# S5 input layer: the shared RMS norm gains a step-major token order, and the input projection reads contiguous token blocks

A Trainium2 kernel in raw Bass, reviewed for correctness before it was run.

## The reference

~~~python
import math
import jax
import jax.numpy as jnp
from jax import lax
import numpy as np
D_MODEL = 1024
BATCH = 1
SEQ = 1024
DEPTH = 2
DEC_BATCH = 8
DEC_SEQ = 4
PAST_LEN = 4096
PAGE_SIZE = 128
N_MIXERS = 2
N_ATTN_LAYERS = (DEPTH + 1) // 2
N_SSM_LAYERS = DEPTH // 2
N_HEADS = 8
Q_LORA = 384
KV_LORA = 256
QK_NOPE = 64
QK_ROPE = 32
QK_HEAD = QK_NOPE + QK_ROPE
V_HEAD = 64
ROPE_THETA = 10000.0
Q_BLOCK = 128
D_SSM = D_MODEL
SSM_GROUP = 16
N_GROUPS = D_SSM // SSM_GROUP
SSM_STATE = 64
DT_MIN = 0.001
DT_MAX = 0.1
D_FF = 2816
CONV_W = 3
NORM_EPS = 1e-6
kernel_name = 'mla_s5_convffn_hybrid_step'
def rmsnorm(x, g):
    xf = x.astype(jnp.float32)
    y = xf * lax.rsqrt(jnp.mean(xf * xf, axis=-1, keepdims=True) + NORM_EPS)
    return (y * g.astype(jnp.float32)).astype(x.dtype)
def rope_tables(pos):
    inv = ROPE_THETA ** (-jnp.arange(QK_ROPE // 2, dtype=jnp.float32) * (2.0 / QK_ROPE))
    ang = pos.astype(jnp.float32)[:, None] * inv[None, :]
    return jnp.cos(ang), jnp.sin(ang)
def apply_rope(x, cos, sin):
    half = x.shape[-1] // 2
    xf = x.astype(jnp.float32)
    x1, x2 = xf[..., :half], xf[..., half:]
    return jnp.concatenate([x1 * cos - x2 * sin, x2 * cos + x1 * sin], axis=-1).astype(x.dtype)
def mla_queries_latents(h, pos, w_in, g_qlat, w_q_up, g_kvlat, g_qn):
    proj = h @ w_in
    cq = proj[..., :Q_LORA]
    ckv = proj[..., Q_LORA:Q_LORA + KV_LORA]
    kpe = proj[..., Q_LORA + KV_LORA:]
    q = (rmsnorm(cq, g_qlat) @ w_q_up).reshape(h.shape[:-1] + (N_HEADS, QK_HEAD))
    cos, sin = rope_tables(pos)
    q = jnp.concatenate([q[..., :QK_NOPE],
                         apply_rope(q[..., QK_NOPE:], cos[:, None, :], sin[:, None, :])], axis=-1)
    q = rmsnorm(q, g_qn)
    return q, rmsnorm(ckv, g_kvlat), apply_rope(kpe, cos, sin)
def mla_keys_values(ckv, kpe, w_kv_up, g_kn):
    kv = (ckv @ w_kv_up).reshape(ckv.shape[:-1] + (N_HEADS, QK_NOPE + V_HEAD))
    k_nope, v = kv[..., :QK_NOPE], kv[..., QK_NOPE:]
    k_pe = jnp.broadcast_to(kpe[..., None, :].astype(k_nope.dtype), k_nope.shape[:-1] + (QK_ROPE,))
    k = rmsnorm(jnp.concatenate([k_nope, k_pe], axis=-1), g_kn)
    return k, v
def causal_attend(q, k, v, q_pos, k_pos):
    s = jnp.einsum('...qhd,...khd->...hqk', q, k).astype(jnp.float32) * (QK_HEAD ** -0.5)
    mask = k_pos[None, :] <= q_pos[:, None]
    s = jnp.where(mask, s, jnp.finfo(jnp.float32).min)
    p = jax.nn.softmax(s, axis=-1).astype(v.dtype)
    return jnp.einsum('...hqk,...khd->...qhd', p, v)
def mla_prompt(h, proj_w, kv_w, w_out):
    b, s, _ = h.shape
    pos = jnp.arange(s)
    q, ckv, kpe = mla_queries_latents(h, pos, *proj_w)
    k, v = mla_keys_values(ckv, kpe, *kv_w)
    nb = s // Q_BLOCK
    qb = jnp.moveaxis(q.reshape(b, nb, Q_BLOCK, N_HEADS, QK_HEAD), 1, 0)
    pb = pos.reshape(nb, Q_BLOCK)
    ob = lax.map(lambda a: causal_attend(a[0], k, v, a[1], pos), (qb, pb))
    o = jnp.moveaxis(ob, 0, 1).reshape(b, s, N_HEADS * V_HEAD)
    return o @ w_out, ckv, kpe
def mla_sample(h, ckv_pool, kpe_pool, page_table, proj_w, kv_w, w_out):
    b, t, _ = h.shape
    past = page_table.shape[1] * PAGE_SIZE
    q_pos = past + jnp.arange(t)
    k_pos = jnp.arange(past + t)
    q, ckv, kpe = mla_queries_latents(h, q_pos, *proj_w)
    def one_sequence(a):
        pt, q1, c1, r1 = a
        c_all = jnp.concatenate([ckv_pool[pt].reshape(past, KV_LORA).astype(c1.dtype), c1], axis=0)
        r_all = jnp.concatenate([kpe_pool[pt].reshape(past, QK_ROPE).astype(r1.dtype), r1], axis=0)
        k, v = mla_keys_values(c_all, r_all, *kv_w)
        return causal_attend(q1, k, v, q_pos, k_pos)
    o = lax.map(one_sequence, (page_table, q, ckv, kpe)).reshape(b, t, N_HEADS * V_HEAD)
    return o @ w_out, ckv, kpe
def s5_mixer(h, s0_re, s0_im, w_in, log_dt, a_re, a_im, b_re, b_im, c_re, c_im, d_skip, w_out):
    f32 = jnp.float32
    bsz, t, _ = h.shape
    u = (h @ w_in).astype(f32).reshape(bsz, t, N_GROUPS, SSM_GROUP)
    dt = jnp.exp(log_dt.astype(f32))
    ar = a_re.astype(f32)
    ai = a_im.astype(f32)
    mag = jnp.exp(ar * dt)
    lr = mag * jnp.cos(ai * dt)
    li = mag * jnp.sin(ai * dt)
    den = ar * ar + ai * ai
    cr = ((lr - 1.0) * ar + li * ai) / den
    ci = (li * ar - (lr - 1.0) * ai) / den
    br = b_re.astype(f32)
    bi = b_im.astype(f32)
    bbr = cr[..., None] * br - ci[..., None] * bi
    bbi = cr[..., None] * bi + ci[..., None] * br
    xr = jnp.einsum('btgc,gpc->btgp', u, bbr)
    xi = jnp.einsum('btgc,gpc->btgp', u, bbi)
    s0r = s0_re.astype(f32)
    s0i = s0_im.astype(f32)
    xr = xr.at[:, 0].add(lr * s0r - li * s0i)
    xi = xi.at[:, 0].add(lr * s0i + li * s0r)
    a_r = jnp.broadcast_to(lr, xr.shape)
    a_i = jnp.broadcast_to(li, xi.shape)
    def combine(e1, e2):
        a1r, a1i, b1r, b1i = e1
        a2r, a2i, b2r, b2i = e2
        return (a1r * a2r - a1i * a2i, a1r * a2i + a1i * a2r,
                a2r * b1r - a2i * b1i + b2r, a2r * b1i + a2i * b1r + b2i)
    _, _, sr, si = lax.associative_scan(combine, (a_r, a_i, xr, xi), axis=1)
    y = (jnp.einsum('gcp,btgp->btgc', c_re.astype(f32), sr)
         - jnp.einsum('gcp,btgp->btgc', c_im.astype(f32), si)
         + d_skip.astype(f32).reshape(N_GROUPS, SSM_GROUP) * u)
    y = jax.nn.gelu(y.reshape(bsz, t, D_SSM)).astype(h.dtype)
    g = y @ w_out
    out = g[..., :D_MODEL] * jax.nn.sigmoid(g[..., D_MODEL:])
    return out, sr[:, -1].astype(s0_re.dtype), si[:, -1].astype(s0_im.dtype)
def conv_ffn(h, prev, w_up, conv_w, conv_b, w_down):
    u = h @ w_up
    t = u.shape[1]
    xp = jnp.concatenate([prev.astype(u.dtype), u], axis=1)
    c = conv_b
    for j in range(CONV_W):
        c = c + conv_w[j] * xp[:, j:j + t]
    val, gate = c[..., :D_FF], c[..., D_FF:]
    return (jax.nn.silu(gate) * val) @ w_down, xp[:, t:]
def setup_inputs(seed: int = 0) -> dict:
    key = jax.random.key(seed)
    ks = iter(jax.random.split(key, 48))
    f32 = jnp.float32
    def nrm(shape, scale):
        return scale * jax.random.normal(next(ks), shape, f32)
    def gain(shape):
        return 1.0 + 0.05 * jax.random.normal(next(ks), shape, f32)
    n_pages = PAST_LEN // PAGE_SIZE
    n_used = DEC_BATCH * n_pages
    n_pool = n_used + max(1, n_used // 4)
    na, ns = N_ATTN_LAYERS, N_SSM_LAYERS
    x_prompt = nrm((BATCH, SEQ, D_MODEL), 1.0)
    x_sample = nrm((DEC_BATCH, DEC_SEQ, D_MODEL), 1.0)
    cache_ckv = nrm((na, n_pool, PAGE_SIZE, KV_LORA), 1.0)
    cache_kpe = nrm((na, n_pool, PAGE_SIZE, QK_ROPE), 1.0)
    state_ssm_re = nrm((ns, DEC_BATCH, N_GROUPS, SSM_STATE), 0.5)
    state_ssm_im = nrm((ns, DEC_BATCH, N_GROUPS, SSM_STATE), 0.5)
    state_conv = nrm((DEPTH, DEC_BATCH, CONV_W - 1, 2 * D_FF), 1.0)
    page_table = jax.random.permutation(next(ks), n_pool)[:n_used].reshape(DEC_BATCH, n_pages).astype(jnp.int32)
    attn_norm = gain((na, D_MODEL))
    attn_w_in = nrm((na, D_MODEL, Q_LORA + KV_LORA + QK_ROPE), D_MODEL ** -0.5)
    attn_q_lat_norm = gain((na, Q_LORA))
    attn_w_q_up = nrm((na, Q_LORA, N_HEADS * QK_HEAD), Q_LORA ** -0.5)
    attn_kv_lat_norm = gain((na, KV_LORA))
    attn_w_kv_up = nrm((na, KV_LORA, N_HEADS * (QK_NOPE + V_HEAD)), KV_LORA ** -0.5)
    attn_q_norm = gain((na, QK_HEAD))
    attn_k_norm = gain((na, QK_HEAD))
    attn_w_out = nrm((na, N_HEADS * V_HEAD, D_MODEL), (N_HEADS * V_HEAD) ** -0.5)
    ssm_norm = gain((ns, D_MODEL))
    ssm_w_in = nrm((ns, D_MODEL, D_SSM), D_MODEL ** -0.5)
    ssm_log_dt = jax.random.uniform(next(ks), (ns, N_GROUPS, SSM_STATE), f32,
                                    minval=math.log(DT_MIN), maxval=math.log(DT_MAX))
    ssm_a_re = -0.5 + nrm((ns, N_GROUPS, SSM_STATE), 0.01)
    ssm_a_im = math.pi * jnp.arange(SSM_STATE, dtype=f32) + nrm((ns, N_GROUPS, SSM_STATE), 0.01)
    ssm_b_re = nrm((ns, N_GROUPS, SSM_STATE, SSM_GROUP), (2 * SSM_GROUP) ** -0.5)
    ssm_b_im = nrm((ns, N_GROUPS, SSM_STATE, SSM_GROUP), (2 * SSM_GROUP) ** -0.5)
    ssm_c_re = nrm((ns, N_GROUPS, SSM_GROUP, SSM_STATE), SSM_STATE ** -0.5)
    ssm_c_im = nrm((ns, N_GROUPS, SSM_GROUP, SSM_STATE), SSM_STATE ** -0.5)
    ssm_d = nrm((ns, D_SSM), 1.0)
    ssm_w_out = nrm((ns, D_SSM, 2 * D_MODEL), D_SSM ** -0.5)
    ffn_norm = gain((DEPTH, D_MODEL))
    ffn_w_up = nrm((DEPTH, D_MODEL, 2 * D_FF), D_MODEL ** -0.5)
    ffn_conv_w = nrm((DEPTH, CONV_W, 2 * D_FF), CONV_W ** -0.5)
    ffn_conv_b = nrm((DEPTH, 2 * D_FF), 0.01)
    ffn_w_down = nrm((DEPTH, D_FF, D_MODEL), D_FF ** -0.5)
    return {
        'x_prompt': x_prompt, 'x_sample': x_sample,
        'cache_ckv': cache_ckv, 'cache_kpe': cache_kpe,
        'state_ssm_re': state_ssm_re, 'state_ssm_im': state_ssm_im,
        'state_conv': state_conv, 'page_table': page_table,
        'attn_norm': attn_norm, 'attn_w_in': attn_w_in, 'attn_q_lat_norm': attn_q_lat_norm,
        'attn_w_q_up': attn_w_q_up, 'attn_kv_lat_norm': attn_kv_lat_norm, 'attn_w_kv_up': attn_w_kv_up,
        'attn_q_norm': attn_q_norm, 'attn_k_norm': attn_k_norm, 'attn_w_out': attn_w_out,
        'ssm_norm': ssm_norm, 'ssm_w_in': ssm_w_in, 'ssm_log_dt': ssm_log_dt,
        'ssm_a_re': ssm_a_re, 'ssm_a_im': ssm_a_im, 'ssm_b_re': ssm_b_re, 'ssm_b_im': ssm_b_im,
        'ssm_c_re': ssm_c_re, 'ssm_c_im': ssm_c_im, 'ssm_d': ssm_d, 'ssm_w_out': ssm_w_out,
        'ffn_norm': ffn_norm, 'ffn_w_up': ffn_w_up, 'ffn_conv_w': ffn_conv_w,
        'ffn_conv_b': ffn_conv_b, 'ffn_w_down': ffn_w_down,
    }
def reference(x_prompt, x_sample, cache_ckv, cache_kpe, state_ssm_re, state_ssm_im, state_conv, page_table,
              attn_norm, attn_w_in, attn_q_lat_norm, attn_w_q_up, attn_kv_lat_norm, attn_w_kv_up,
              attn_q_norm, attn_k_norm, attn_w_out,
              ssm_norm, ssm_w_in, ssm_log_dt, ssm_a_re, ssm_a_im, ssm_b_re, ssm_b_im,
              ssm_c_re, ssm_c_im, ssm_d, ssm_w_out,
              ffn_norm, ffn_w_up, ffn_conv_w, ffn_conv_b, ffn_w_down):
    xp, xs = x_prompt, x_sample
    bp = xp.shape[0]
    conv_zero = jnp.zeros((bp, CONV_W - 1, 2 * D_FF), xp.dtype)
    ssm_zero = jnp.zeros((bp, N_GROUPS, SSM_STATE), jnp.float32)
    ckv_p, kpe_p, ckv_s, kpe_s = [], [], [], []
    sre_p, sim_p, sre_s, sim_s = [], [], [], []
    conv_p, conv_s = [], []
    for i in range(DEPTH):
        j = i // N_MIXERS
        if i % N_MIXERS == 0:
            proj_w = (attn_w_in[j], attn_q_lat_norm[j], attn_w_q_up[j], attn_kv_lat_norm[j], attn_q_norm[j])
            kv_w = (attn_w_kv_up[j], attn_k_norm[j])
            mp, c_p, r_p = mla_prompt(rmsnorm(xp, attn_norm[j]), proj_w, kv_w, attn_w_out[j])
            ms, c_s, r_s = mla_sample(rmsnorm(xs, attn_norm[j]), cache_ckv[j], cache_kpe[j], page_table,
                                      proj_w, kv_w, attn_w_out[j])
            ckv_p.append(c_p)
            kpe_p.append(r_p)
            ckv_s.append(c_s)
            kpe_s.append(r_s)
        else:
            ssm_w = (ssm_w_in[j], ssm_log_dt[j], ssm_a_re[j], ssm_a_im[j], ssm_b_re[j], ssm_b_im[j],
                     ssm_c_re[j], ssm_c_im[j], ssm_d[j], ssm_w_out[j])
            mp, r_p, i_p = s5_mixer(rmsnorm(xp, ssm_norm[j]), ssm_zero, ssm_zero, *ssm_w)
            ms, r_s, i_s = s5_mixer(rmsnorm(xs, ssm_norm[j]), state_ssm_re[j], state_ssm_im[j], *ssm_w)
            sre_p.append(r_p)
            sim_p.append(i_p)
            sre_s.append(r_s)
            sim_s.append(i_s)
        xp = xp + mp
        xs = xs + ms
        ffn_w = (ffn_w_up[i], ffn_conv_w[i], ffn_conv_b[i], ffn_w_down[i])
        fp, cv_p = conv_ffn(rmsnorm(xp, ffn_norm[i]), conv_zero, *ffn_w)
        fs, cv_s = conv_ffn(rmsnorm(xs, ffn_norm[i]), state_conv[i], *ffn_w)
        conv_p.append(cv_p)
        conv_s.append(cv_s)
        xp = xp + fp
        xs = xs + fs
    return (xp, xs,
            jnp.stack(ckv_p), jnp.stack(kpe_p), jnp.stack(sre_p), jnp.stack(sim_p), jnp.stack(conv_p),
            jnp.stack(ckv_s), jnp.stack(kpe_s), jnp.stack(sre_s), jnp.stack(sim_s), jnp.stack(conv_s))
_drawn_inputs = setup_inputs
def setup_inputs(seed=0):
    import zlib
    import numpy as np
    out = dict(_drawn_inputs(seed))
    spreads = {}
    factors = {'cache_kpe': 3.773,
     'attn_q_lat_norm': 7.87,
     'attn_q_norm': 7.988,
     'attn_k_norm': 8.0,
     'ssm_a_re': 4.056,
     'ffn_conv_b': 5.606}
    for name, (base, spread) in spreads.items():
        noise = np.random.default_rng([zlib.crc32(name.encode()), seed]).standard_normal(out[name].shape)
        drawn = base * np.exp(spread * noise) if base else spread * noise
        out[name] = jnp.asarray(drawn.astype(out[name].dtype))
    for name, factor in factors.items():
        out[name] = (out[name] * factor).astype(out[name].dtype)
    return out
~~~

## The kernel before

This version passed the check below.

Parts that the change does not touch are left out, as marked.

~~~python
from contextlib import ExitStack
import numpy as np
import concourse.bass as bass
from concourse import mybir
F32 = mybir.dt.float32
F32R = mybir.dt.float32r
I32 = mybir.dt.int32
ACT = mybir.ActivationFunctionType
ALU = mybir.AluOpType
AXX = mybir.AxisListType.X
P = 128
DM, KT = 1024, 8
TP, NSEQ, NDEC = 1024, 8, 4
TS = NSEQ * NDEC
T = TP + TS
CH = 352
NCH = T // CH
EPS = 1e-6
H, QL, KVL, NOPE, ROPE, VH = 8, 384, 256, 64, 32, 64
QKH = NOPE + ROPE
PROJ = QL + KVL + ROPE
SCALE = float(QKH) ** -0.5
PAST, PAGE = 4096, 128
NPAGE = PAST // PAGE
NEG = -1.0e30
NB = TP // P + 1
# ... lines 27 to 40 left out
def project(nc, io, resid, consts, keep):
    ident = consts["ident"]
    qT, kT, v_all, qT_s, kT_s, c_new = (keep[n] for n in ("qT", "kT", "v_all", "qT_s", "kT_s", "c_new"))
    with ExitStack() as ctx:
        def sb(name, shape, dt=F32):
            return ctx.enter_context(nc.sbuf_tensor("pj_" + name, shape, dt))
        def ps(name, shape):
            return ctx.enter_context(nc.psum_tensor("pj_" + name, shape, F32))
        def sem(name):
            return ctx.enter_context(nc.semaphore("pj_" + name))
# ... lines 51 to 149 left out
        def _(pool):
            pool.wait_ge(wts_in, 16 * 6)
            pool.wait_ge(wq_in, 16)
            for k in range(QL // P):
                nc.gpsimd.tensor_scalar(w_q[:, k, :], w_q[:, k, :], g_q[:, k:k + 1], None, ALU.mult).then_inc(wq_scaled, 1)
            nc.gpsimd.tensor_tensor(g_qk[:, 2:3], g_qk[:, 0:1], g_qk[:, 1:2], ALU.mult).then_inc(wq_scaled, 1)
            def step(b):
                n = rows_of(b)
                pool.wait_ge(x_kept, b + 1)
                nc.gpsimd.tensor_copy(resid[:, :, cols(b)], xT[:, :, 0:n]).then_inc(x_stored, 1)
            staged(pool, step, 0, NB - 1, NB)
        @block.tensor
        def _(pe):
# ... lines 163 to 201 left out
            def keys_values(b):
# ... lines 203 to 210 left out
                mm.then_inc(kv_done, 1)
            def turn_heads(b, first, done):
                n = rows_of(b)
                for h in range(H):
                    mm = nc.tensor.transpose(turn[0:QKH, h, 0:n], qk[0:n, first + h, :], ident[0:n, 0:n])
                mm.then_inc(done, 1)
            def step(i):
# ... lines 218 to 221 left out
                if in_range(i, 2, NB):
                    pe.wait_ge(h_done, i - 1)
                    wait_at_least(pe, k_kept, i - 2)
                    pe.wait_ge(l_kept, i if in_range(i, 1, NB) else i - 1)
                    turn_heads(i - 2, 0, q_turned)
                if in_range(i, 1, NB):
# ... lines 228 to 325 left out
        def _(dve):
            dve.wait_ge(wts_in, 16 * 6)
            def scale_rows():
                for k in range(KT):
                    if k % (KT // 2) == 0:
                        dve.wait_ge(w_in_in[k // (KT // 2)], 16)
                    nc.vector.tensor_scalar(w_in[:, k, :], w_in[:, k, :], g_x[:, k:k + 1], None, ALU.mult).then_inc(w_scaled, 1)
            def block_scale(b):
                n = rows_of(b)
                dve.wait_ge(x_sq, b + 1)
                wait_at_least(dve, x_sd, b)
                nc.vector.tensor_scalar(stat[0:n, 1:2], stat[0:n, 0:1], 1.0 / DM, EPS, ALU.mult, ALU.add).then_inc(x_ms, 1)
            def block_inverse(b):
                n = rows_of(b)
                dve.wait_ge(x_sd, b + 1)
                wait_at_least(dve, pj_kept, b)
                nc.vector.reciprocal(stat[0:n, 3:4], stat[0:n, 2:3]).then_inc(x_rs, 1)
            def norm_latents(b):
                n = rows_of(b)
                dve.wait_ge(l_sq, b + 1)
                nc.vector.tensor_scalar(stat[0:n, 6:8], stat[0:n, 4:6], EPS, None, ALU.add).then_inc(l_ms, 1)
                dve.wait_ge(l_sd, b + 1)
                nc.vector.reciprocal(stat[0:n, 10:12], stat[0:n, 8:10])
# ... lines 349 to 370 left out
            def norm_heads(b):
# ... lines 372 to 390 left out
                dve.drain()
                nc.vector.tensor_scalar(stat_qk[0:n, 0, :], stat_qk[0:n, 2, :], EPS, None, ALU.add).then_inc(h_ms, 1)
            def scale_heads(b):
                n = rows_of(b)
# ... lines 395 to 397 left out
                nc.vector.tensor_tensor(qk[0:n, :, :], qk[0:n, :, :],
                                        stat_qk[0:n, 2, :].unsqueeze(2).to_broadcast([n, 2 * H, QKH]), ALU.mult).then_inc(h_done, 1)
            def step(i):
                if in_range(i, 1, NB):
# ... lines 402 to 420 left out
def make_constants(nc, ctx):
    ident = ctx.enter_context(nc.sbuf_tensor("ident", [P, P], F32))
    ones = ctx.enter_context(nc.sbuf_tensor("ones", [P, P], F32))
    cleared = ctx.enter_context(nc.semaphore("consts_cleared"))
# ... lines 425 to 433 left out
def attend_prompt(nc, consts, keep, o_all):
    ident, qT, kT, v_all = consts["ident"], keep["qT"], keep["kT"], keep["v_all"]
    NQ = TP // P
    with ExitStack() as ctx:
        def sb(name, shape, dt=F32):
            return ctx.enter_context(nc.sbuf_tensor("pa_" + name, shape, dt))
        def sem(name):
            return ctx.enter_context(nc.semaphore("pa_" + name))
# ... lines 442 to 448 left out
        scores = ctx.enter_context(nc.psum_tensor("pa_scores", [P, 2, TP], F32))
        turn = ctx.enter_context(nc.psum_tensor("pa_turn", [P, 2, 4, P], F32))
        out = ctx.enter_context(nc.psum_tensor("pa_out", [P, 2, 512], F32))
# ... lines 452 to 464 left out
        GT = sum(len(g) for g in groups)
# ... lines 466 to 481 left out
        def _(pe):
# ... lines 483 to 504 left out
            def values(h, i):
# ... lines 506 to 514 left out
                mm.then_inc(o_done, 1)
            def head(h, half, first):
                for i in range(NQ):
                    score(h, half, i)
# ... lines 519 to 531 left out
        def _(dve):
            dve.wait_ge(mask_made, 1)
            def row_top(h, i):
# ... lines 535 to 540 left out
                dve.drain()
                nc.vector.tensor_scalar(top[:, i % 2:i % 2 + 1], top[:, 2 + i % 2:3 + i % 2], -SCALE, None, ALU.mult).then_inc(top_done, 1)
            def keep_probsT(h, i):
                n = h * NQ + i
# ... lines 545 to 552 left out
            def keep_out(h, i):
                n = h * NQ + i
                dve.wait_ge(p_done, n + 1)
                nc.vector.reciprocal(inv[:, i % 4:i % 4 + 1], mass[:, i % 4:i % 4 + 1]).then_inc(mass_done, 1)
                dve.drain()
                dve.wait_ge(o_done, n + 1)
                nc.vector.tensor_scalar(o_all[:, i, bass.ds(h * VH, VH)], out[:, i % 2, 0:VH],
                                        inv[:, i % 4:i % 4 + 1], None, ALU.mult).then_inc(o_kept, 1)
            def head(h, first):
                for i in range(NQ):
                    row_top(h, i)
# ... lines 564 to 581 left out
        def _(act):
# ... lines 583 to 592 left out
            def keep_probsT(h, i):
                n = h * NQ + i
                for x, (j, m) in enumerate(groups[i]):
                    if (before[i] + x) % 2 == 1:
# ... lines 597 to 600 left out
                        nc.scalar.activation(probsT[:, i % 2, j:j + m, :], turn[:, 1, 0:m, :], ACT.Copy).then_inc(pt_kept, 1)
            def head(h, first):
                for i in range(NQ):
                    exponentials(h, i)
# ... lines 605 to 614 left out
def attend_cache(nc, io, consts, keep, o_new):
    ident, ones = consts["ident"], consts["ones"]
    qT_s, kT_s, c_new = keep["qT_s"], keep["kT_s"], keep["c_new"]
    QC = H * NDEC
    KK = KVL // P
    GP = 4
    NG = NPAGE // GP
    RG = 4
    HALF = H * NOPE // 2
    with ExitStack() as ctx:
        def sb(name, shape, dt=F32):
            return ctx.enter_context(nc.sbuf_tensor("ca_" + name, shape, dt))
        def ps(name, shape):
            return ctx.enter_context(nc.psum_tensor("ca_" + name, shape, F32))
        def sem(name):
            return ctx.enter_context(nc.semaphore("ca_" + name))
# ... lines 631 to 721 left out
        def stream(b, page, at):
            for p in range(NPAGE):
                if not isinstance(b, int) or b < NSEQ:
                    page(b, p)
                if p in at:
                    at[p](b)
        def behind(work, b, p):
            if p >= 2:
                work(b, p - 2)
# ... lines 731 to 758 left out
        def _(pool):
# ... lines 760 to 770 left out
            def page(b, p):
                if p % GP == 0:
# ... lines 773 to 775 left out
                    if not isinstance(g, int) or g >= RG:
                        pool.wait_ge(kpe_ss, g - RG + 1)
                    nc.gpsimd.tensor_tensor(kpe_sq[:, at, :, :], kpe[:, at, :, :], kpe[:, at, :, :], ALU.mult).then_inc(kpe_sqd, 1)
                if p == 0 and (not isinstance(b, int) or b >= 2):
                    pool.wait_ge(pv_done, b - 1)
# ... lines 781 to 950 left out
        def _(dve):
# ... lines 952 to 1006 left out
            def mean_square(b):
                if in_range(b, 1, NSEQ):
# ... lines 1009 to 1013 left out
                    dve.drain()
                    nc.vector.tensor_scalar(rms[:, 0, :, :], ssum[:, s, :, :], 1.0 / QKH, EPS, ALU.mult, ALU.add).then_inc(ms_done, 1)
            def scale_scores(b):
                if in_range(b, 1, NSEQ):
# ... lines 1018 to 1027 left out
            def row_top(b):
                if in_range(b, 1, NSEQ):
                    dve.wait_ge(top_turned, b)
                    nc.vector.tensor_reduce(top_row[:, :], misc[0:QC, 0:P], AXX, ALU.max)
                    dve.drain()
                    nc.vector.tensor_scalar(top_diag[:, :], ident[0:QC, 0:QC], top_row[:, 0:1], None, ALU.mult).then_inc(diag_done, 1)
            def shift(b):
                if in_range(b, 1, NSEQ):
# ... lines 1036 to 1038 left out
            def mean(b):
                if in_range(b, 2, NSEQ):
                    dve.wait_ge(pv_done, b - 1)
                    nc.vector.reciprocal(inv_mass[:, :], misc[0:QC, KVL:KVL + 1])
                    dve.drain()
                    nc.vector.tensor_scalar(mean_c[:, :], misc[0:QC, 0:KVL], inv_mass[:, 0:1], None, ALU.mult).then_inc(mean_done, 1)
            def step(b):
                if isinstance(b, int) and b == NSEQ:
# ... lines 1047 to 1051 left out
            nc.vector.tensor_copy(o_new[:, :], kn[0:TS, 0, 0, :]).then_inc(o_kept, 1)
def three_pass(nc, out, w_hi, w_lo, x_hi, x_lo, first, last):
    passes = ((w_hi, x_hi), (w_hi, x_lo), (w_lo, x_hi))
    for n, (w, x) in enumerate(passes):
        for c in range(NCH):
            mm = nc.tensor.matmul(out(c), w, x(c), start=(first and n == 0), stop=(last and n == 2))
    return mm
def chunk(c):
    return slice(c * CH, (c + 1) * CH)
def add_attention(nc, io, consts, resid, o_all, o_new):
    ident = consts["ident"]
    KO = H * VH // P
    with ExitStack() as ctx:
        def sb(name, shape, dt=F32):
            return ctx.enter_context(nc.sbuf_tensor("ao_" + name, shape, dt))
        def sem(name):
            return ctx.enter_context(nc.semaphore("ao_" + name))
# ... lines 1069 to 1073 left out
        turn = ctx.enter_context(nc.psum_tensor("ao_turn", [P, 2, KO, P], F32))
        acc = ctx.enter_context(nc.psum_tensor("ao_acc", [P, 2, NCH, 512], F32))
# ... lines 1076 to 1109 left out
                mm.then_inc(done, 1)
        @block.scalar
        def _(act):
            for b in range(NB):
                n = rows(b)
                act.wait_ge(turned, b + 1)
                nc.scalar.activation(oT_hi[:, :, b * P:b * P + n], turn[:, b % 2, :, 0:n], ACT.Copy).then_inc(hi_done, 1)
            act.wait_ge(w_in, 16)
            for k in range(KO):
                nc.scalar.activation(w_hi[:, k, :], w[:, k, :], ACT.Copy).then_inc(w_split, 1)
        @block.vector
        def _(dve):
            for b in range(NB):
                n = rows(b)
                dve.wait_ge(hi_done, b + 1)
                nc.vector.tensor_tensor(oT_lo[:, :, b * P:b * P + n], turn[:, b % 2, :, 0:n], oT_hi[:, :, b * P:b * P + n], ALU.subtract).then_inc(lo_done, 1)
            for k in range(KO):
                dve.wait_ge(w_split, k + 1)
                nc.vector.tensor_tensor(w_lo[:, k, :], w[:, k, :], w_hi[:, k, :], ALU.subtract).then_inc(w_low, 1)
            for m in range(KT):
                dve.wait_ge(done, m + 1)
                cur = resid[:, m, :].rearrange("p (c n) -> p c n", c=NCH)
                nc.vector.tensor_tensor(cur, cur, acc[:, m % 2, :, 0:CH], ALU.add).then_inc(added, 1)
class Norm:
    def __init__(self, nc, sem, consts, resid, gain, work, total, inv, spread, h_hi, h_lo):
        self.nc, self.consts, self.resid, self.gain, self.h_hi, self.h_lo = nc, consts, resid, gain, h_hi, h_lo
        self.work, self.total, self.inv, self.spread = work, total, inv, spread
        self.slots = work.shape[1]
        self.squared = sem("n_squared")
        self.summed = sem("n_summed")
        self.spread_done = sem("n_spread")
        self.ms_done = sem("n_ms")
        self.sd_done = sem("n_sd")
        self.scaled = sem("n_scaled")
        self.hi_done = sem("n_hi")
        self.lo_done = sem("n_lo")
    def on_tensor(self, pe):
        pe.wait_ge(self.summed, KT - 1)
        for c in range(NCH):
            self.nc.tensor.matmul(self.spread[:, c, 0:CH], self.consts["ones"][:, :], self.total[:, chunk(c)],
                                  start=True, stop=True).then_inc(self.spread_done, 1)
    def on_scalar(self, act, meanwhile=lambda: None):
        nc = self.nc
        for k in range(KT):
            if k >= self.slots:
                act.wait_ge(self.summed, max(1, k - self.slots))
            nc.scalar.activation(self.work[:, k % self.slots, 0:T], self.resid[:, k, :], ACT.Square).then_inc(self.squared, 1)
        meanwhile()
        for c in range(NCH):
            act.wait_ge(self.ms_done, c + 1)
            nc.scalar.activation(self.inv[:, chunk(c)], self.inv[:, chunk(c)], ACT.Sqrt).then_inc(self.sd_done, 1)
        for k in range(KT):
            act.wait_ge(self.scaled, k + 1)
            nc.scalar.activation(self.h_hi[:, k, :], self.work[:, k % self.slots, 0:T], ACT.Copy).then_inc(self.hi_done, 1)
    def on_vector(self, dve, meanwhile=lambda: None):
        nc = self.nc
        for k in range(1, KT):
            dve.wait_ge(self.squared, k + 1)
            before = self.work[:, 0, 0:T] if k == 1 else self.total
            if k >= 2:
                dve.wait_ge(self.summed, k - 1)
            nc.vector.tensor_tensor(self.total, before, self.work[:, k % self.slots, 0:T], ALU.add).then_inc(self.summed, 1)
        meanwhile()
        for c in range(NCH + 1):
            if c < NCH:
                dve.wait_ge(self.spread_done, c + 1)
                nc.vector.tensor_scalar(self.inv[:, chunk(c)], self.spread[:, c, 0:CH], 1.0 / DM, EPS,
                                        ALU.mult, ALU.add).then_inc(self.ms_done, 1)
            if c > 0:
                dve.wait_ge(self.sd_done, c)
                nc.vector.reciprocal(self.inv[:, chunk(c - 1)], self.inv[:, chunk(c - 1)])
        dve.drain()
        for k in range(KT + 1):
            if k < KT:
                if k >= self.slots:
                    dve.wait_ge(self.hi_done, k + 1 - self.slots)
                    dve.wait_ge(self.lo_done, k + 1 - self.slots)
                nc.vector.scalar_tensor_tensor(out=self.work[:, k % self.slots, 0:T], in0=self.resid[:, k, :], scalar=self.gain[:, k:k + 1],
                                               in1=self.inv, op0=ALU.mult, op1=ALU.mult).then_inc(self.scaled, 1)
            if k > 0:
                dve.wait_ge(self.hi_done, k)
                nc.vector.tensor_tensor(self.h_lo[:, k - 1, :], self.work[:, (k - 1) % self.slots, 0:T], self.h_hi[:, k - 1, :],
                                        ALU.subtract).then_inc(self.lo_done, 1)
DFF = 2816
NT = DFF // P
NU = 2 * NT
GJ = 2
NPAIR = NT // GJ
NDP = KT * NCH
def ffn(nc, io, consts, resid, layer):
    ident = consts["ident"]
    pre = f"f{layer}_"
    with ExitStack() as ctx:
        def sb(name, shape, dt=F32):
            return ctx.enter_context(nc.sbuf_tensor(pre + name, shape, dt))
        def sem(name):
            return ctx.enter_context(nc.semaphore(pre + name))
        gain = sb("gain", [P, KT])
        h_hi = sb("h_hi", [P, KT, T], F32R)
        h_lo = sb("h_lo", [P, KT, T], F32R)
        wu = sb("wu", [P, 2, KT, P])
        wu_hi = sb("wu_hi", [P, 2, KT, P], F32R)
        wu_lo = sb("wu_lo", [P, 2, KT, P], F32R)
# ... lines 1213 to 1224 left out
        up = ctx.enter_context(nc.psum_tensor(pre + "up", [P, 2, NCH, 512], F32))
        down = ctx.enter_context(nc.psum_tensor(pre + "down", [P, 2, 512], F32))
# ... lines 1227 to 1268 left out
        def _(sp):
            with nc.allow_non_contiguous_dma(reason="one gain vector"):
                sp.dma_start(gain[:, :], io["ffn_norm"][layer:layer + 1].rearrange("a (k p) -> p (a k)", p=P)).then_inc(gain_in, 16)
            def load_up(j, half):
                n = j * 2 + half
# ... lines 1274 to 1306 left out
        def _(pool):
# ... lines 1308 to 1315 left out
            low_up(0, 1)
            pool.wait_ge(norm.lo_done, KT)
            nc.gpsimd.memset(u_row[:, :, 0:2], 0.0).then_inc(zeroed, 1)
            def step(g):
# ... lines 1320 to 1331 left out
        def _(pe):
            norm.on_tensor(pe)
            def up_tile(j, half):
# ... lines 1335 to 1338 left out
                elif n == 1:
                    pe.wait_ge(norm.ms_done, NCH)
                for k in range(KT):
                    if isinstance(n, int) and n == 0:
                        pe.wait_ge(norm.lo_done, k + 1)
                    mm = three_pass(nc, lambda c: up[:, half, c, 0:CH], wu_hi[:, half, k, :], wu_lo[:, half, k, :],
                                    lambda c: h_hi[:, k, chunk(c)], lambda c: h_lo[:, k, chunk(c)], k == 0, k == KT - 1)
                mm.then_inc(up_done, 1)
            def down_pair(g):
                pe.wait_ge(a_lo_done, GJ * (g + 1))
# ... lines 1349 to 1385 left out
        def _(act):
            def high_up(j, half):
                n = j * 2 + half
                act.wait_ge(wu_in[half], 16 * (j + 1))
                if not isinstance(n, int) or n >= 2:
                    act.wait_ge(up_done, n - 1)
                nc.scalar.activation(wu_hi[:, half, :, :], wu[:, half, :, :], ACT.Copy).then_inc(wu_hi_done, 1)
            def high_down(g, jj):
# ... lines 1394 to 1397 left out
            def keep_tile(j, half):
                n = j * 2 + half
                t = j + half * NT
                act.wait_ge(up_done, n + 1)
                if not isinstance(j, int) or j >= 1:
                    act.wait_ge(a_lo_done if half == 0 else act_done, j)
                src = up[:, half, :, 0:CH]
                nc.scalar.activation(conv[:, half, :].rearrange("p (c n) -> p c n", c=NCH), src, ACT.Identity,
# ... lines 1406 to 1426 left out
            act.wait_ge(small_kept, len(small) + 1)
            act.wait_ge(norm.lo_done, KT)
            def step(g):
                if not tiles_in(g):
# ... lines 1431 to 1450 left out
        def _(dve):
# ... lines 1452 to 1457 left out
            def parts(j, half):
# ... lines 1459 to 1482 left out
                def far_new():
                    nc.vector.scalar_tensor_tensor(out=c_new, in0=u_new[:, half, :, 0:NDEC], scalar=w[0], in1=c_new,
                                                   op0=ALU.mult, op1=ALU.add).then_inc(conv_done, 1)
                return near, near_new, far, far_new
            def all_parts(j, half):
# ... lines 1488 to 1508 left out
            def add(g, x):
                dve.wait_ge(down_done, g * NDP + x + 1)
                cur = resid[:, x // NCH, chunk(x % NCH)]
                nc.vector.tensor_tensor(cur, cur, down[:, x % 2, 0:CH], ALU.add).then_inc(added, 1)
            def step(g):
                between = {}
# ... lines 1515 to 1537 left out
def write_out(nc, io, consts, resid):
    ident = consts["ident"]
    with ExitStack() as ctx:
        def sem(name):
            return ctx.enter_context(nc.semaphore("wo_" + name))
        rows = ctx.enter_context(nc.sbuf_tensor("wo_rows", [P, 4, DM], F32))
        turn = ctx.enter_context(nc.psum_tensor("wo_turn", [P, 4, DM], F32))
# ... lines 1545 to 1582 left out
L = 8
NK = TP // L
NKS = NK + NSEQ
GC, NST = 16, 64
NG = DM // GC
NPR = NG // 2
PK = KT // 2
GK = P // GC
TWO_PI = 2.0 * np.pi
PI_A = 6.28125
PI_B = float(np.float32(np.round((TWO_PI - PI_A) * 2.0 ** 21) / 2.0 ** 21))
PI_C = float(np.float32(TWO_PI - PI_A - PI_B))
ROUND = 1.5 * 2.0 ** 23
DT, AR, AI, MAG, TH, N1, R, HALF, SN, SH, LR1, DEN, CR, CI, X1, X2, LD = range(17)
MUL, ADD, SUB = ALU.mult, ALU.add, ALU.subtract
class Parameters:
    def __init__(self, nc, sb, sem, consts, turn, powers, b_bar, scratch):
        self.nc, self.consts, self.turn, self.powers, self.b_bar = nc, consts, turn, powers, b_bar
        self.natural = sb("natural", [NPR, 3, P])
# ... lines 1602 to 1633 left out
    def vector_steps(self, dve):
        nc = self.nc
        def tt(out, a, b, op):
            nc.vector.tensor_tensor(out, a, b, op)
            dve.drain()
        def ts(out, a, s1, op0, s2=None, op1=None):
            nc.vector.tensor_scalar(out, a, s1, s2, op0, op1) if op1 is not None else nc.vector.tensor_scalar(out, a, s1, None, op0)
            dve.drain()
        return tt, ts, lambda i: self.v[:, i, :]
    def arguments(self, dve):
# ... lines 1644 to 1660 left out
        ts(c(R), c(R), 3.1415925, ALU.min, -3.1415925, ALU.max)
        nc.vector.tensor_scalar(c(HALF), c(R), 0.5, None, MUL).then_inc(self.args_done, 1)
    def discrete(self, dve):
        nc, powers, b_bar, v = self.nc, self.powers, self.b_bar, self.v
# ... lines 1665 to 1710 left out
def s5_inputs(nc, io, consts, resid, u, powers, b_bar):
    ident = consts["ident"]
    NQ, QC = 4, DM // 4
    QG = QC // GC
    with ExitStack() as ctx:
        def sb(name, shape, dt=F32):
            return ctx.enter_context(nc.sbuf_tensor("si_" + name, shape, dt))
        def ps(name, shape):
            return ctx.enter_context(nc.psum_tensor("si_" + name, shape, F32))
        def sem(name):
            return ctx.enter_context(nc.semaphore("si_" + name))
        gain = sb("gain", [P, KT])
        h_hi = sb("h_hi", [P, KT, T], F32R)
        h_lo = sb("h_lo", [P, KT, T], F32R)
        w = sb("w", [P, KT, QC])
        w_hi = sb("w_hi", [P, 2, KT, QC], F32R)
        w_lo = sb("w_lo", [P, 2, KT, QC], F32R)
        rows = sb("rows", [P, QG, L, GC])
        new_rows = sb("new_rows", [TS, QC])
        new_slots = sb("new_slots", [NSEQ, QG, L, GC])
        flat = u[:, :, :].rearrange("p g k -> p (g k)")
        work = flat[:, 0:4 * T].rearrange("p (a t) -> p a t", a=4)
        total, inv = flat[:, 4 * T:5 * T], flat[:, 5 * T:6 * T]
        spread = ps("spread", [P, NCH, 512])
        up = ps("up", [P, 2, 512])
        turn = ps("turn", [P, 2, 512])
        turn_new = ps("turn_new", [P, 512])
        norm = Norm(nc, sem, consts, resid, gain, work, total, inv, spread, h_hi, h_lo)
        params = Parameters(nc, sb, sem, consts, turn_new, powers, b_bar,
                            flat[:, 6 * T:6 * T + 2 * NPR * GC].rearrange("p (a x c) -> p a x c", a=2, c=GC))
        gain_in = sem("gain_in")
        w_in = sem("w_in")
        w_hi_done = sem("w_hi_done")
        w_lo_done = sem("w_lo_done")
        cleared = sem("cleared")
        new_done = sem("new_done")
        new_kept = sem("new_kept")
        new_moved = sem("new_moved")
        up_done = sem("up_done")
        up_kept = sem("up_kept")
        turned = sem("turned")
        kept = sem("kept")
        new_turned = sem("new_turned")
        new_u = sem("new_u")
        block = ctx.enter_context(nc.Block())
        def move_new(sp, q):
            sp.wait_ge(new_kept, q + 1)
            if q == 0:
                sp.wait_ge(cleared, 1)
            else:
                sp.wait_ge(new_turned, q)
            for t in range(NDEC):
                sp.dma_start(new_slots[:, :, NDEC - 1 - t, :], new_rows[t:TS:NDEC, :].rearrange("p (g c) -> p g c", c=GC)).then_inc(new_moved, 16)
        @block.sync
        def _(sp):
            params.on_sync(sp, io)
            with nc.allow_non_contiguous_dma(reason="one gain vector"):
                sp.dma_start(gain[:, :], io["ssm_norm"].rearrange("a (k p) -> p (a k)", p=P)).then_inc(gain_in, 16)
            src = io["ssm_w_in"][0].rearrange("(k p) n -> p k n", p=P)
            for q in range(NQ):
# ... lines 1771 to 1780 left out
        def _(pool):
            nc.gpsimd.memset(new_slots[:, :, :, :], 0.0).then_inc(cleared, 1)
        @block.tensor
        def _(pe):
            params.on_tensor(pe)
            norm.on_tensor(pe)
            for q in range(NQ):
                pe.wait_ge(w_lo_done, q + 1)
                def product(out, cols):
                    n = 0
                    for k in range(KT):
                        if q == 0 and cols.start == TP:
                            pe.wait_ge(norm.lo_done, k + 1)
                        for a, b in ((h_hi, w_hi), (h_lo, w_hi), (h_hi, w_lo)):
                            mm = nc.tensor.matmul(out, a[:, k, cols], b[:, q % 2, k, :], start=(n == 0), stop=(n == 3 * KT - 1))
                            n += 1
                    return mm
                if q >= 1:
                    pe.wait_ge(up_kept, q * (L + 1) - 1)
                product(up[0:TS, 0, 0:QC], slice(TP, T)).then_inc(up_done, 1)
                for j in range(L):
                    n = q * (L + 1) + 1 + j
                    if n >= 2:
                        pe.wait_ge(up_kept, n - 1)
                    product(up[:, (1 + j) % 2, 0:QC], slice(j, TP, L)).then_inc(up_done, 1)
                pe.wait_ge(up_kept, (q + 1) * (L + 1))
                for b in range(QG // 4):
                    n = q * (QG // 4) + b
                    if n >= 2:
                        pe.wait_ge(kept, n - 1)
                    for g in range(4):
                        mm = nc.tensor.transpose(turn[:, n % 2, g * P:(g + 1) * P], rows[:, b * 4 + g, :, :], ident[:, :])
                    mm.then_inc(turned, 1)
                pe.wait_ge(new_moved, 16 * NDEC * (q + 1))
                if q >= 1:
                    pe.wait_ge(new_u, q)
                for g in range(QG):
                    mm = nc.tensor.transpose(turn_new[:, g * NSEQ:(g + 1) * NSEQ], new_slots[:, g, :, :],
                                             ident[0:NSEQ, 0:NSEQ])
                mm.then_inc(new_turned, 1)
        @block.scalar
        def _(act):
            def high(q):
                act.wait_ge(w_in, 16 * (q + 1))
                if q >= 2:
                    act.wait_ge(up_done, (q - 1) * (L + 1))
                nc.scalar.activation(w_hi[:, q % 2, :, :], w[:, :, :], ACT.Copy).then_inc(w_hi_done, 1)
            params.on_scalar(act)
            norm.on_scalar(act, lambda: high(0))
            for q in range(NQ):
                for j in range(-1, L):
                    n = q * (L + 1) + 1 + j
                    act.wait_ge(up_done, n + 1)
                    if j < 0:
                        if q >= 1:
                            act.wait_ge(new_moved, 16 * NDEC * q)
                        act.wait_ge(up_kept, n) if n else None
                        nc.scalar.activation(new_rows[:, :], up[0:TS, 0, 0:QC], ACT.Copy).then_inc(new_kept, 1)
                        act.wait_ge(new_kept, q + 1)
                        act.sem_inc(up_kept, 1)
                        continue
                    if j == 0 and q >= 1:
                        act.wait_ge(turned, q * (QG // 4))
                    nc.scalar.activation(rows[:, :, L - 1 - j, :], up[:, (1 + j) % 2, 0:QC].rearrange("p (g c) -> p g c", c=GC), ACT.Copy).then_inc(up_kept, 1)
                    if j == 2 and q + 1 < NQ:
                        high(q + 1)
        @block.vector
        def _(dve):
# ... lines 1849 to 1853 left out
            norm.on_vector(dve, lambda: low(0))
            dve.wait_ge(norm.lo_done, KT)
            params.discrete(dve)
            for q in range(NQ):
                if q + 1 < NQ:
                    low(q + 1)
                for b in range(QG // 4):
                    n = q * (QG // 4) + b
                    dve.wait_ge(turned, n + 1)
                    nc.vector.tensor_copy(u[:, 4 * n:4 * n + 4, 0:NK], turn[:, n % 2, :].rearrange("p (g k) -> p g k", g=4)).then_inc(kept, 1)
                dve.wait_ge(new_turned, q + 1)
                nc.vector.tensor_copy(u[:, QG * q:QG * (q + 1), NK:NKS],
                                      turn_new[:, 0:QG * NSEQ].rearrange("p (g b) -> p g b", g=QG)).then_inc(new_u, 1)
def s5_system(nc, io, consts, powers, b_bar, c_t, gain_t, toeplitz):
    ident = consts["ident"]
    CP = 8
    NC = NPR // CP
    with ExitStack() as ctx:
        def sb(name, shape, dt=F32):
            return ctx.enter_context(nc.sbuf_tensor("ss_" + name, shape, dt))
        def ps(name, shape):
            return ctx.enter_context(nc.psum_tensor("ss_" + name, shape, F32))
        def sem(name):
            return ctx.enter_context(nc.semaphore("ss_" + name))
# ... lines 1878 to 1906 left out
        SPAN = P - GC
# ... lines 1908 to 2020 left out
def s5_states(nc, io, consts, u, powers, gain_t, s, s_new):
    ident = consts["ident"]
    RUN = 16
    NRUN = NK // RUN
    OWN = 22
    with ExitStack() as ctx:
        def sb(name, shape, dt=F32):
            return ctx.enter_context(nc.sbuf_tensor("st_" + name, shape, dt))
        def ps(name, shape):
            return ctx.enter_context(nc.psum_tensor("st_" + name, shape, F32))
        def sem(name):
            return ctx.enter_context(nc.semaphore("st_" + name))
# ... lines 2033 to 2055 left out
        NQ = NG // 4
# ... lines 2057 to 2105 left out
        def _(pool):
# ... lines 2107 to 2110 left out
            recurrence(pool, nc.gpsimd, slice(OWN, NPR), t3[:, 0], t3[:, 1], w1[:, OWN // 2:], w2[:, OWN // 2:])
            nc.gpsimd.tensor_copy(end[:, :, NSEQ, OWN:], s[:, :, OWN:, NK]).then_inc(end_done, 1)
        @block.tensor
        def _(pe):
# ... lines 2115 to 2119 left out
            for q in range(NQ):
                if q == 3:
                    pe.wait_ge(s_kept, 2)
                if q >= 4:
                    pe.wait_ge(v_kept_act if q % 2 == 0 else v_kept_dve, 4 * ((q - 4) // 2 + 1))
                for i in range(4):
                    g = q * 4 + i
# ... lines 2127 to 2153 left out
        def _(dve):
# ... lines 2155 to 2196 left out
            recurrence(dve, nc.vector, slice(0, OWN), t1[:, :, 0:OWN, :], t2[:, :, 0:OWN, :], w1[:, 0:OWN // 2], w2[:, 0:OWN // 2])
            nc.vector.tensor_copy(end[:, :, NSEQ, 0:OWN], s[:, :, 0:OWN, NK]).then_inc(end_done, 1)
def s5_outputs(nc, consts, u, powers, c_t, toeplitz, s, s_new, spare):
    ident = consts["ident"]
    with ExitStack() as ctx:
        def sb(name, shape, dt=F32):
            return ctx.enter_context(nc.sbuf_tensor("sy_" + name, shape, dt))
        def ps(name, shape):
            return ctx.enter_context(nc.psum_tensor("sy_" + name, shape, F32))
        def sem(name):
            return ctx.enter_context(nc.semaphore("sy_" + name))
# ... lines 2208 to 2314 left out
def s5_gate(nc, io, resid, y_t):
    with ExitStack() as ctx:
        def sb(name, shape, dt=F32):
            return ctx.enter_context(nc.sbuf_tensor("sg_" + name, shape, dt))
        def sem(name):
            return ctx.enter_context(nc.semaphore("sg_" + name))
# ... lines 2321 to 2327 left out
        acc = ctx.enter_context(nc.psum_tensor("sg_acc", [P, 2, NCH, 512], F32))
# ... lines 2329 to 2350 left out
        def _(pe):
            for n in range(2 * KT):
                m, side = n // 2, n % 2
                pe.wait_ge(w_lo_done, n + 1)
                if m >= 1:
                    pe.wait_ge(*((sig_done, m) if side == 0 else (prod_done, m)))
                for k in range(KT):
                    if n == 0:
# ... lines 2359 to 2363 left out
        def _(act):
# ... lines 2365 to 2373 left out
            for m in range(KT):
                act.wait_ge(done, 2 * m + 1)
                if m >= 1:
                    act.wait_ge(prod_done, m)
                nc.scalar.activation(sig[:, :, :], acc[:, 0, :, 0:CH], ACT.Sigmoid).then_inc(sig_done, 1)
                if m + 1 < KT:
                    high(2 * m + 2)
                    high(2 * m + 3)
        @block.vector
        def _(dve):
# ... lines 2384 to 2391 left out
            for m in range(KT):
# ... lines 2393 to 2396 left out
                if m >= 1:
                    dve.wait_ge(added, m)
                nc.vector.tensor_tensor(prod[:, :, :], acc[:, 1, :, 0:CH], sig[:, :, :], ALU.mult).then_inc(prod_done, 1)
                dve.wait_ge(prod_done, m + 1)
                cur = resid[:, m, :].rearrange("p (c n) -> p c n", c=NCH)
# ... lines 2402 to 2404 left out
def s5_layer(nc, io, consts, resid, clear_semaphores):
    with ExitStack() as ctx:
        def sb(name, shape):
            return ctx.enter_context(nc.sbuf_tensor("s5_" + name, shape, F32))
# ... lines 2409 to 2413 left out
        with ExitStack() as inner:
            c_t = inner.enter_context(nc.sbuf_tensor("s5_c_t", [P, 2, NPR, GC], F32))
            toeplitz = inner.enter_context(nc.sbuf_tensor("s5_toeplitz", [P, NG, L, GC], F32))
            s_new = inner.enter_context(nc.sbuf_tensor("s5_s_new", [P, 2, NPR, NSEQ], F32))
            gains = ExitStack()
            gain_t = gains.enter_context(nc.sbuf_tensor("s5_gain_t", [P, NG, 2, NST], F32))
            s5_system(nc, io, consts, powers, b_bar, c_t, gain_t, toeplitz)
            with ExitStack() as held:
                s = held.enter_context(nc.sbuf_tensor("s5_s", [P, 2, NPR, 1 + NKS], F32))
# ... lines 2423 to 2426 left out
def build(nc, io):
    numbers = range(min(nc.free_semaphores), max(nc.free_semaphores) + 1)
    def clear_semaphores():
        with nc.Block() as block:
# ... lines 2431 to 2433 left out
    with ExitStack() as ctx:
        def sb(name, shape, stack=ctx):
            return stack.enter_context(nc.sbuf_tensor(name, shape, F32))
# ... lines 2437 to 2452 left out
        ffn(nc, io, consts, resid, 0)
        s5_layer(nc, io, consts, resid, clear_semaphores)
        clear_semaphores()
        ffn(nc, io, consts, resid, 1)
# ... lines 2457 to 2467 left out
def kernel(**inputs):
# ... lines 2469 to 2483 left out
    for name, value in arrays.items():
        io[name] = nc.dram_tensor(name, value.shape, mybir.dt.from_np(value.dtype), kind="ExternalInput").ap()
    for name, shape in outputs.items():
        io[name] = nc.dram_tensor(name, shape, F32, kind="ExternalOutput").ap()
# ... lines 2488 to 2500 left out
~~~

## The change

The S5 input projection takes every eighth token as its stationary operand, `h_hi[:, k, slice(j, TP, L)]`, a strided read. The change lets `Norm` write its normalised output with the prompt tokens regrouped by step, so that the tokens of step j occupy columns j*NK to (j+1)*NK and the projection loads contiguous columns. The inverse RMS is permuted once, by having the reciprocal write into the `total` buffer, whose sums have served their purpose. The gain multiplication then reads `resid` in step order. The FFN layers pass no `steps` and keep the old path.

~~~diff
--- before.py
+++ after.py
@@ -1130,9 +1130,10 @@
                 dve.wait_ge(done, m + 1)
                 cur = resid[:, m, :].rearrange("p (c n) -> p c n", c=NCH)
                 nc.vector.tensor_tensor(cur, cur, acc[:, m % 2, :, 0:CH], ALU.add).then_inc(added, 1)
 class Norm:
-    def __init__(self, nc, sem, consts, resid, gain, work, total, inv, spread, h_hi, h_lo):
+    def __init__(self, nc, sem, consts, resid, gain, work, total, inv, spread, h_hi, h_lo, steps=None):
+        self.steps = steps
         self.nc, self.consts, self.resid, self.gain, self.h_hi, self.h_lo = nc, consts, resid, gain, h_hi, h_lo
         self.work, self.total, self.inv, self.spread = work, total, inv, spread
         self.slots = work.shape[1]
         self.squared = sem("n_squared")
@@ -1176,17 +1177,35 @@
                 nc.vector.tensor_scalar(self.inv[:, chunk(c)], self.spread[:, c, 0:CH], 1.0 / DM, EPS,
                                         ALU.mult, ALU.add).then_inc(self.ms_done, 1)
             if c > 0:
                 dve.wait_ge(self.sd_done, c)
-                nc.vector.reciprocal(self.inv[:, chunk(c - 1)], self.inv[:, chunk(c - 1)])
+                if self.steps is None:
+                    nc.vector.reciprocal(self.inv[:, chunk(c - 1)], self.inv[:, chunk(c - 1)])
+                else:
+                    n, first = self.steps, (c - 1) * CH // self.steps
+                    stop = min(c * CH, TP)
+                    nc.vector.reciprocal(self.total[:, 0:TP].rearrange("p (j k) -> p k j", j=n)[:, first:stop // n, :],
+                                         self.inv[:, (c - 1) * CH:stop].rearrange("p (k j) -> p k j", j=n))
+                    if stop < c * CH:
+                        nc.vector.reciprocal(self.total[:, stop:c * CH], self.inv[:, stop:c * CH])
         dve.drain()
         for k in range(KT + 1):
             if k < KT:
                 if k >= self.slots:
                     dve.wait_ge(self.hi_done, k + 1 - self.slots)
                     dve.wait_ge(self.lo_done, k + 1 - self.slots)
-                nc.vector.scalar_tensor_tensor(out=self.work[:, k % self.slots, 0:T], in0=self.resid[:, k, :], scalar=self.gain[:, k:k + 1],
-                                               in1=self.inv, op0=ALU.mult, op1=ALU.mult).then_inc(self.scaled, 1)
+                if self.steps is None:
+                    nc.vector.scalar_tensor_tensor(out=self.work[:, k % self.slots, 0:T], in0=self.resid[:, k, :], scalar=self.gain[:, k:k + 1],
+                                                   in1=self.inv, op0=ALU.mult, op1=ALU.mult).then_inc(self.scaled, 1)
+                else:
+                    by_step = "p (j k) -> p j k"
+                    nc.vector.scalar_tensor_tensor(out=self.work[:, k % self.slots, 0:TP].rearrange(by_step, j=self.steps),
+                                                   in0=self.resid[:, k, 0:TP].rearrange("p (k j) -> p j k", j=self.steps),
+                                                   scalar=self.gain[:, k:k + 1],
+                                                   in1=self.total[:, 0:TP].rearrange(by_step, j=self.steps), op0=ALU.mult, op1=ALU.mult)
+                    nc.vector.scalar_tensor_tensor(out=self.work[:, k % self.slots, TP:T], in0=self.resid[:, k, TP:T],
+                                                   scalar=self.gain[:, k:k + 1], in1=self.total[:, TP:T],
+                                                   op0=ALU.mult, op1=ALU.mult).then_inc(self.scaled, 1)
             if k > 0:
                 dve.wait_ge(self.hi_done, k)
                 nc.vector.tensor_tensor(self.h_lo[:, k - 1, :], self.work[:, (k - 1) % self.slots, 0:T], self.h_hi[:, k - 1, :],
                                         ALU.subtract).then_inc(self.lo_done, 1)
@@ -1734,9 +1753,9 @@
         spread = ps("spread", [P, NCH, 512])
         up = ps("up", [P, 2, 512])
         turn = ps("turn", [P, 2, 512])
         turn_new = ps("turn_new", [P, 512])
-        norm = Norm(nc, sem, consts, resid, gain, work, total, inv, spread, h_hi, h_lo)
+        norm = Norm(nc, sem, consts, resid, gain, work, total, inv, spread, h_hi, h_lo, steps=L)
         params = Parameters(nc, sb, sem, consts, turn_new, powers, b_bar,
                             flat[:, 6 * T:6 * T + 2 * NPR * GC].rearrange("p (a x c) -> p a x c", a=2, c=GC))
         gain_in = sem("gain_in")
         w_in = sem("w_in")
@@ -1801,9 +1820,9 @@
                 for j in range(L):
                     n = q * (L + 1) + 1 + j
                     if n >= 2:
                         pe.wait_ge(up_kept, n - 1)
-                    product(up[:, (1 + j) % 2, 0:QC], slice(j, TP, L)).then_inc(up_done, 1)
+                    product(up[:, (1 + j) % 2, 0:QC], slice(j * NK, (j + 1) * NK)).then_inc(up_done, 1)
                 pe.wait_ge(up_kept, (q + 1) * (L + 1))
                 for b in range(QG // 4):
                     n = q * (QG // 4) + b
                     if n >= 2:
~~~

## The check

The check is the build for the chip, then a run in the instruction-level simulator with its race detector on. The run must end, and the outputs must be finite and agree with the reference within bounds. The ways it can end:

A. it passes
B. a data race: two accesses to the same memory (SBUF, PSUM or DRAM) that nothing orders, a PSUM bank conflict among them
C. a semaphore race: a wait that different increments can meet, or an increment or clear that is not ordered with a wait and can change what the wait sees
D. deadlock or hang: instructions wait on each other for ever, whether the build finds the cycle, the simulator stops, or the run times out
E. NaN or inf turns up in an output or on the way
F. wrong values: finite, but they differ from the reference by more than the check allows
G. a read of memory that was never written or still holds another tile's data, or an access out of bounds
H. the build refuses the kernel: no space, an operand or instruction that the hardware rules do not allow, or a check of the builder such as low-precision accumulation
I. the chip stops the program with an error

## The review, before the run

**`total` as the target of the reciprocal (least trusted).** Before the change the reciprocal ran in place on `inv`, and `total` was never written after the sums. Now `total` has a late writer, so its earlier readers matter.

- The readers on PE are the three matmuls in `on_tensor`. They read `self.total[:, chunk(c)]` and each increments `spread_done` by one. PE waits only for `summed` at KT - 1 and then issues all three without a pause.
- The vector loop at c = 1 waits for `spread_done` >= 2, writes `inv` chunk 1, waits for `sd_done` >= 1, and issues the reciprocal of chunk 0.
- With n = 8, first = 0 and stop = 352, that reciprocal writes `total` columns j*128 + 0..43 for every j from 0 to 7. It is scattered over the whole prompt range, not confined to chunk 0.
- The third matmul reads columns 704..1055. The reciprocal writes 768..811 (j = 6) and 896..939 (j = 7), so the two overlap in 88 columns.

The possible orderings are these. `spread_done` >= 2 covers only matmuls 0 and 1. `sd_done` 1 comes from ScalarE after `ms_done` 1, which follows `spread_done` 1. The `meanwhile` callback, `low(0)`, runs before the loop and handles weights. `spread_done` >= 3 is first awaited at c = 2, after the write. No chain leads from the third matmul's read to the first reciprocal's write.

In practice the Sqrt round trip probably leaves the matmul time to finish, so values might come out right. That is timing, not an ordering, and a race detector should report it. The reciprocals of chunks 1 and 2 follow `spread_done` >= 3 and are safe. Waiting for `spread_done` >= NCH before the first reciprocal would close the gap.

**`work`, now written by two instructions.** Only the second `scalar_tensor_tensor` carries `scaled`, while ScalarE reads all of `0:T`. This relies on in-order completion on VectorE. The Trainium skill's VectorE page describes the pipe emptying before the next operation starts, so this is a smaller doubt. The slot-reuse waits on `hi_done` and `lo_done` still stand before both writes.

**Semaphore counts.** `scaled` still rises once per k, `ms_done` and `sd_done` once per chunk, and `spread_done` three times. No wait changed its value. No new deadlock or semaphore race appears.

**`inv`.** The reciprocal reads a chunk after `sd_done` >= c, as before. Nothing rewrites that chunk until `u` is filled.

**Shapes and coverage.** 352/8 = 44, so the k ranges are 0..44, 44..88 and 88..128. At c = 3, stop = min(1056, 1024) = 1024 and 320/8 = 40 rows fit. The tail writes `total[:, 1024:1056]`. All 1056 columns are written before use, with a `dve.drain()` between.

**Layout.** `total` and `work` hold token k*8 + j at j*128 + k. `resid` is read through `"p (k j) -> p j k"`, which gives the same token. The projection's `slice(j * NK, (j + 1) * NK)` selects 128 columns, the tokens that `slice(j, TP, L)` selected. The sampled tokens keep `TP:T`. `h_lo` is taken from the same `work` and `h_hi` columns, so the split stays consistent.

**Other users.** Both `h` buffers are local to `s5_inputs`, and in the lines shown only `product` reads them outside `Norm`. The other path, with `steps=None`, is unchanged.

**Aliasing with `u`.** `total` ends at 5T and the parameter scratch begins at 6T. VectorE writes `u` only after `lo_done` reaches KT, behind the last read of `total`.

**Build rules and numerics.** The views have at most two free dimensions, stay inside their buffers and start in the same partition. Arithmetic per element is unchanged.

Chances: A 7%, B 86%, C 1%, D 1%, E 1%, F 2%, G 1%, H 1%, I 0%.

Forecast: B

## The result

The version failed with a data race.

~~~text
RaceCondition: Single-core race (core 0)
WRITE(s5_u) without proper synchronization with prior op READ(s5_u) which is PE instruction #10335, but this WRITE is only synchronized with PE instructions through #10334.
Prior Instruction I-15990 :  PE Matmult out=[dt.float32@si_spread_set+1024:[[1536, 128], [1, 352]]] in=[dt.float32@s5_u_set+4928:[[8704, 128], [1, 352]], dt.float32@ones_set:[[128, 128], [1, 128]]] start_tensor_calc=True stop_tensor_calc=True tile_size=(128, 128) tile_position=(0, 0)  update:S[si_n_spread]++1
Current Instruction I-17248 : DVE Reciprocal wait:S[si_n_sd]>=1 out=[dt.float32@s5_u_set+4224:[[8704, 128], [1, 44], [128, 8]]] in=[dt.float32@s5_u_set+5280:[[8704, 128], [1, 352]]] 
~~~

## The repair

A later version passed the same check. Against the failing version:

~~~diff
--- before.py
+++ after.py
@@ -1176,18 +1176,19 @@
                 dve.wait_ge(self.spread_done, c + 1)
                 nc.vector.tensor_scalar(self.inv[:, chunk(c)], self.spread[:, c, 0:CH], 1.0 / DM, EPS,
                                         ALU.mult, ALU.add).then_inc(self.ms_done, 1)
             if c > 0:
                 dve.wait_ge(self.sd_done, c)
                 if self.steps is None:
                     nc.vector.reciprocal(self.inv[:, chunk(c - 1)], self.inv[:, chunk(c - 1)])
                 else:
                     n, first = self.steps, (c - 1) * CH // self.steps
+                    dve.wait_ge(self.spread_done, NCH)
                     stop = min(c * CH, TP)
                     nc.vector.reciprocal(self.total[:, 0:TP].rearrange("p (j k) -> p k j", j=n)[:, first:stop // n, :],
                                          self.inv[:, (c - 1) * CH:stop].rearrange("p (k j) -> p k j", j=n))
                     if stop < c * CH:
                         nc.vector.reciprocal(self.total[:, stop:c * CH], self.inv[:, stop:c * CH])
         dve.drain()
         for k in range(KT + 1):
             if k < KT:
                 if k >= self.slots:
~~~

## Why

**The fault.** The change moves the output of the reciprocal from `inv` to `total` and permutes it on the way. The wait that precedes the first reciprocal was sized for the old, in-place form.

`on_tensor` reads `total` three times, once for each c, through `self.total[:, chunk(c)]`. Each matmul adds one to `spread_done`. Nothing on PE separates the three except program order.

On VectorE the loop runs like this:

- At c = 0 it waits for `spread_done` >= 1 and writes chunk 0 of `inv`. It issues no reciprocal.
- At c = 1 it waits for `spread_done` >= 2, writes chunk 1 of `inv`, waits for `sd_done` >= 1, and issues the reciprocal of chunk 0.
- `spread_done` >= 3 is awaited only at c = 2, after that reciprocal.

The wait on `sd_done` adds nothing about the third matmul. ScalarE raises `sd_done` to 1 after `ms_done` 1, and `ms_done` 1 needs only the first matmul.

**The overlap.** With `steps` = 8, first = 0 and stop = 352, the first reciprocal writes k = 0..43 for j = 0..7, at columns j*128 + k of `total`. The third matmul reads columns 704..1055. The common columns are 768..811 (j = 6) and 896..939 (j = 7), 88 in all. Under the old code the reciprocal wrote only its own chunk of `inv`, which no matmul in `on_tensor` reads, so the gap did no harm.

**The message.** `total` begins at 4*T = 4224 in `u`.

- The prior read starts at `s5_u_set+4928`, that is 4224 + 704 = 2*CH into `total`. Its output is `si_spread_set+1024` = 2*512. Both give c = 2, the third matmul.
- The write starts at `s5_u_set+4224` with steps `[1, 44], [128, 8]`. Its input is `s5_u_set+5280` = 5*T, the start of `inv`. That is the reciprocal of chunk 0, at loop trip c = 1.
- The detector knows of order only through PE instruction #10334, one short of #10335. This fits `spread_done` >= 2, the count reached by the second matmul.

The message names `s5_u` because `total` and `inv` are views of `u`.

**The repair.** One line is added, `dve.wait_ge(self.spread_done, NCH)`, between the wait on `sd_done` and the reciprocal. NCH is 1056/352 = 3, so the first reciprocal now waits for the increment carried by the third matmul, the last reader of `total` on PE. This cures the fault: the missing order from read to write now exists, and the overlapping columns have been read before they are overwritten.

At c = 2 and c = 3 the line repeats what the wait at c = 2 on `spread_done` already gave, so only its execution at c = 1 matters. It adds no deadlock, because the three matmuls in `on_tensor` have no wait between them and VectorE has already waited for the second. It sits in the `else` branch, so the FFN path is untouched.

**What has nothing to do with it.** The step-major reads of `resid`, the split into two `scalar_tensor_tensor` instructions with one `scaled` increment, and the new `slice(j * NK, (j + 1) * NK)` are the same in the version that passed.

**What is not settled.** No run shows whether the failing version would have computed wrong numbers, or whether the third matmul would in fact have finished before the write. The speed gain from contiguous reads is also not shown.

## On a chip

It could do harm on a chip: by the Trainium skill's page "Trainium Architecture — The Big Picture" the engines run in parallel and are ordered only by semaphores, so the reciprocal may replace sums that the third matmul has not yet read. By the code, tokens 768..811 and 896..939 could then be normalised by wrong values, with nothing in the kernel to notice. Whether the timing would ever allow it is not shown; VectorE's write of chunk 1 of `inv`, which stands between the second matmul and the reciprocal, makes it less likely.

## The review in hindsight

The review named the fault, the two instructions and the right letter.

The deciding step was to ask who still reads `total` once it gains a late writer. It then worked out the footprint of the permuted write instead of treating it as chunk 0: "It is scattered over the whole prompt range, not confined to chunk 0." Intersecting that with 704..1055 gave the 88 columns. Following both `spread_done` and `sd_done` back to PE showed that neither reached the third matmul. It also refused to accept likely timing as an order, and the wait it proposed is the one the repair added.

One flaw is real but minor. For the two writers of `work` it leaned on the pipe emptying before the next operation. The Trainium skill's page "VectorE: DVE Perf Modes" calls that a start-to-start gap and not a data-visibility fence, so it is a weak ground for the claim. The detector accepted these lines in the repaired version, so the low rank given to that doubt was right for this check; that does not settle the point for a chip.

## What to carry to other kernels

When a change gives a finished buffer a second use as an output, list every earlier reader and look for a wait that covers each of them. When a write becomes permuted, compute its footprint over the whole buffer, because a per-chunk wait that was enough for an in-place write may no longer match the columns touched. Follow each semaphore back to the instruction that raises it: a wait on a value derived from chunk 0 may say nothing about the reader of chunk 2, as here.
